# A change to a kernel

A Trainium2 kernel in raw Bass for eight cores. Each change is traced through the code before it is run; then its result is given, and at the end why.

## The inputs

From the reference program:

~~~python
D_MODEL = 1024
BATCH = 1
SEQ = 1024
DEPTH = 1
CTX_LEN = 256
GRID_W = 64
POOL_WIDTH = D_MODEL
POOL_GROUPS = 4
POOL_GROUP_DIM = POOL_WIDTH // POOL_GROUPS
POOL_WINDOWS = (2, 4, 8, 16)
N_HEADS = 16
QK_NOPE = 128
QK_ROPE = 64
V_DIM = 128
Q_LORA = 256
KV_LORA = 128
MLA_WIDTH = N_HEADS * V_DIM
ROPE_THETA = 10000.0
Q_BLOCK = 128
NORM_EPS = 1e-6
IN_SPLITS = (POOL_WIDTH, POOL_WIDTH, Q_LORA, KV_LORA + QK_ROPE, MLA_WIDTH, D_MODEL, D_MODEL)
IN_WIDTH = sum(IN_SPLITS)
kernel_name = "hybrid_pool_mla_prefix_dit_block"
_drawn_inputs = setup_inputs
def setup_inputs(seed: int = 0) -> dict:
    key = jax.random.key(seed)
    ks = jax.random.split(key, 20)
    f32 = jnp.float32
    n = lambda k, shape, s: jax.random.normal(k, shape, f32) * s
    return {
        "x": n(ks[0], (BATCH, SEQ, D_MODEL), 1.0),
        "c": n(ks[1], (BATCH, D_MODEL), 1.0),
        "ctx": n(ks[2], (BATCH, CTX_LEN, D_MODEL), 1.0),
        "c_ctx": n(ks[3], (D_MODEL,), 1.0),
        "ada_w": n(ks[4], (DEPTH, D_MODEL, 3 * D_MODEL), D_MODEL ** -0.5),
        "ada_b": n(ks[5], (DEPTH, 3 * D_MODEL), 0.02),
        "norm_g": 1.0 + n(ks[6], (DEPTH, D_MODEL), 0.05),
        "w_in": n(ks[7], (DEPTH, D_MODEL, IN_WIDTH), D_MODEL ** -0.5),
        "b_gate": n(ks[8], (DEPTH, 2 * D_MODEL), 0.02),
        "w_pool": n(ks[9], (DEPTH, POOL_GROUPS, POOL_GROUP_DIM, POOL_GROUP_DIM), POOL_GROUP_DIM ** -0.5),
        "pool_scale": 1.0 + n(ks[10], (DEPTH, POOL_WIDTH), 0.1),
        "q_norm_g": 1.0 + n(ks[11], (DEPTH, Q_LORA), 0.05),
        "w_qb": n(ks[12], (DEPTH, Q_LORA, N_HEADS * (QK_NOPE + QK_ROPE)), Q_LORA ** -0.5),
        "kv_norm_g": 1.0 + n(ks[13], (DEPTH, KV_LORA), 0.05),
        "w_kvb": n(ks[14], (DEPTH, KV_LORA, N_HEADS * (QK_NOPE + V_DIM)), KV_LORA ** -0.5),
        "w_proj_pool": n(ks[15], (DEPTH, POOL_WIDTH, D_MODEL), POOL_WIDTH ** -0.5),
        "w_proj_mla": n(ks[16], (DEPTH, MLA_WIDTH, D_MODEL), MLA_WIDTH ** -0.5),
        "w_out": n(ks[17], (DEPTH, D_MODEL, D_MODEL), D_MODEL ** -0.5),
        "final_g": 1.0 + n(ks[18], (D_MODEL,), 0.05),
    }
def setup_inputs(seed=0):
    import zlib
    import numpy as np
    out = dict(_drawn_inputs(seed))
    spreads = {}
    factors = {'ctx': 8.0,
     'ada_b': 4.093,
     'norm_g': 2.679,
     'b_gate': 8.0,
     'q_norm_g': 8.0,
     'kv_norm_g': 8.0}
    for name, (base, spread) in spreads.items():
        noise = np.random.default_rng([zlib.crc32(name.encode()), seed]).standard_normal(out[name].shape)
        drawn = base * np.exp(spread * noise) if base else spread * noise
        out[name] = __import__('jax').numpy.asarray(drawn.astype(out[name].dtype))
    for name, factor in factors.items():
        out[name] = (out[name] * factor).astype(out[name].dtype)
    return out
~~~

## The kernel

This version passes the check below. Parts that the changes do not touch are left out, as marked.

~~~python
from contextlib import ExitStack
import numpy as np
import concourse.bass as bass
from concourse import mybir
F32 = mybir.dt.float32
F32R = mybir.dt.float32r
BF16 = mybir.dt.bfloat16
ACT = mybir.ActivationFunctionType
ALU = mybir.AluOpType
AX_X = mybir.AxisListType.X
CORES = 8
P = 128
D = 1024
KT = D // P
SEQ = 1024
CTX = 256
XT = SEQ // P
CT = CTX // P
NKT = XT + CT
KEYS = NKT * P
BANK = 512
HEADS = 16
PAIRS = HEADS // 2
HG = 4
GROUP_COLS = HG * P
NOPE = 128
ROPE = 64
RH = ROPE // 2
VD = 128
QL = 256
QLT = QL // P
KVL = 128
KVW = KVL + ROPE
WINDOWS = (2, 4, 8, 16)
GROUPS = len(WINDOWS)
GD = D // GROUPS
HALO = max(WINDOWS) // 2
LO_ROWS = 32
HALO_ROWS = 2 * LO_ROWS
QKT = KT // 4
GRID_W = 64
EPS = 1e-6
SCALE = float(NOPE + ROPE) ** -0.5
O_U, O_GP, O_QA = 0, D, 2 * D
O_KV = O_QA + QL
O_GM = O_KV + KVW
O_MP = O_GM + HEADS * VD
O_MM = O_MP + D
V_C, V_CC, V_SC, V_SH, V_NG, V_QG = 0, 8, 16, 24, 32, 40
V_KG = 42
V_END = 43
PW = 2048
NR = 5
NH = 4
WARM_UP = 14
XB = 4
QUADS, QUAD = 4, P // 4
POOL_PARTS = 4
STEP_UNITS = [[("gm", 0)], [("mix", 0), ("gp", 0)], [("gp", 1)], [("gm", 1)], [("pp", 0)], [("pp", 1)],
              [("mp", 0)], [("pm", 0), ("pm", 1)], [("gm", 2)], [("mp", 1)], [("gm", 3)], [("pm", 2)], [("pm", 3)],
              [], [("mm", 0)], [("pm", 4), ("gate", 0), ("pm", 5), ("gate", 1)]]
TAIL_UNITS = [("mm", 1), ("pm", 6), ("pm", 7), ("wo", 0)]
HALVED = ("mm", 0)
UNIT_PIECES = {"gm": 2, "gp": 2, "mp": 2, "mm": 2, "pp": 2, "pm": 1, "mix": 1, "wo": 4, "gate": 0}
RAW_KINDS = ("scale", "shift", "x", "qn", "qr", "kb", "mix", "gate")
GATE_AFTER = {("gm", 3): 0, ("pm", 2): 1, ("pm", 3): 2, ("mm", 0): 3}
GATE_STEPS = (11, 12, 13, 14)
LATE_STEP = 12
FIRST_PIECES = [("scale", 0), ("scale", 1), ("scale", 2), ("scale", 3), ("x", 0), ("shift", 0), ("x", 1), ("x", 2),
                ("shift", 1), ("shift", 2), ("x", 3), ("shift", 3), ("x", 4), ("qa", 0), ("u", 0), ("qn", 0),
                ("qn", 1), ("qr", 0), ("u", 1), ("kb", 0), ("u", 2), ("u", 3)]
def stream_order():
    pieces = list(FIRST_PIECES)
    for units in STEP_UNITS + [TAIL_UNITS]:
        for kind, n in units:
            pieces += [(kind, n * UNIT_PIECES[kind] + j) for j in range(UNIT_PIECES[kind])]
            if (kind, n) in GATE_AFTER:
                pieces.append(("gate", GATE_AFTER[kind, n]))
    return pieces
PIECES = stream_order()
AT = {p: i for i, p in enumerate(PIECES)}
SPLIT = [p for p in PIECES if p[0] not in RAW_KINDS]
SPLIT_AT = {p: j for j, p in enumerate(SPLIT)}
CTX_WEIGHTS = (3, 4, 5, 6)
HIGH_AFTER = {8: [("qa", 0)]}
HALVES = [p for p in PIECES if p[0] in ("gm", "gp", "mp", "mm", "pp", "wo") and p[1] % UNIT_PIECES[p[0]] < (
    2 if p[0] == "wo" else 1)]
HALF_AT = {p: n for n, p in enumerate(HALVES)}
def unit_pieces(unit):
    kind, n = unit
    return [(kind, n * UNIT_PIECES[kind] + j) for j in range(UNIT_PIECES[kind])]
def step_pieces(h):
    units = STEP_UNITS[h] if h < HEADS else TAIL_UNITS if h == HEADS else []
    pieces = [p for u in units for p in unit_pieces(u) if p in SPLIT_AT]
    if HALVED in units:
        del pieces[0]
    if h + 1 < HEADS and HALVED in STEP_UNITS[h + 1]:
        pieces.append(unit_pieces(HALVED)[0])
    return pieces
POOL_LOW = {("qa", 0), ("u", 0), ("u", 1), ("u", 2)}
# ... lines 101 to 103 left out
def lo_on_pool(p):
    return p in POOL_LOW
LO_COUNT = {}
for _p in SPLIT:
    LO_COUNT[_p] = 1 + sum(1 for q in SPLIT[:SPLIT_AT[_p]] if lo_on_pool(q) == lo_on_pool(_p))
def out_pair(h):
    return (h - 3) // 2 if h >= 3 and h % 2 else None
def turn_group(h):
    return (h - 7) // 4 if h >= 7 and h % 4 == 3 else None
def w_uses():
    uses = [("kv", t) for t in range(NKT - 1)] + [("qa", 0), ("kv", NKT - 1)]
    uses += [("qnT", 0), ("u", 0), ("u", 1), ("qr", 0), ("qr", 1), ("u", 2), ("u", 3)]
    for h in range(HEADS):
        uses += opening_uses(h) + further_uses(h)
    return uses + [("o", PAIRS - 1), ("zT", 3), ("mm", 1), ("pm", 6), ("yT", 0), ("pm", 7), ("yT", 1)]
def opening_uses(h):
    if h == 1:
        return [("dT", 0), ("dT", 1)]
    if h == 4:
        return [("zpT", 0), ("zpT", 1)]
    return [] if turn_group(h) is None else [("zT", turn_group(h))]
def further_uses(h):
    uses = []
    if out_pair(h) is not None:
        uses.append(("o", out_pair(h)))
    for kind, n in STEP_UNITS[h]:
        if kind == "mix":
            uses += [(kind, 0), (kind, 1)]
        else:
            uses.append((kind, n))
    return uses
W_USES = w_uses()
W_AT = {u: n for n, u in enumerate(W_USES)}
W_BANK = [(n + (n > W_AT["o", PAIRS - 1]) + (n > W_AT["pm", 6])) % 2 for n in range(len(W_USES))]
def used_before(use):
    n = W_AT[use]
    return max((i for i in range(n) if W_BANK[i] == W_BANK[n]), default=None)
T_USES = [("x", n) for n in range(2 * NKT)] + [("win", n) for n in range(4)]
T_USES += [("qn", n) for n in range(HEADS // 4)] + [("q2", n) for n in range(HEADS // 4)]
T_AT = {u: n for n, u in enumerate(T_USES)}
T_PT = len(T_USES)
T_ELSEWHERE = [T_AT["win", n] for n in (2, 3)]
PT_CHUNKS = ((0, 4), (4, 8), (8, NKT))
LATENT_CHUNKS = PT_CHUNKS
L_KR = len(LATENT_CHUNKS)
L_Q = L_KR + NKT // 2
L_END = L_Q + HEADS // 4
SHIFT_AFTER = (4, 6, 7, 8)
END_PARTS = ((0, BANK), (BANK, BANK + BANK // 2), (BANK + BANK // 2, D))
S_CHUNKS = ((0, 512), (512, 1024), (1024, KEYS))
ROWS = [("mix", 0), ("mix", 1), ("mp", 0), ("mp", 1), ("mm", 0), ("mm", 1)]
ROW_AT = {r: n for n, r in enumerate(ROWS)}
TANH = [u for u in W_USES if u[0] in ("gm", "gp", "mp", "mm")]
TANH_AT = {u: n for n, u in enumerate(TANH)}
TURNED = [u for u in W_USES if u[0] in ("zT", "zpT", "yT")]
TURNED_AT = {u: n for n, u in enumerate(TURNED)}
TURNED_KINDS = ("zT", "zpT", "yT")
# ... lines 161 to 163 left out
    def __init__(self, engine, sem):
        self.engine, self.sem, self.n = engine, sem, 0
    def __call__(self, instruction):
        instruction.then_inc(self.sem, 1)
        self.n += 1
        self.engine.wait_ge(self.sem, self.n)
def mm3(nc, out, ah, al, bh, bl, first, last):
    nc.tensor.matmul(out, ah, bh, start=first, stop=False)
    nc.tensor.matmul(out, ah, bl, start=False, stop=False)
    return nc.tensor.matmul(out, al, bh, start=False, stop=last)
def build_program(nc, k):
    with ExitStack() as ctx:
        def sb(name, shape, dt=F32, place=ctx):
            return place.enter_context(nc.sbuf_tensor(name, shape, dt))
        def sem(name):
            return ctx.enter_context(nc.semaphore(name))
# ... lines 180 to 243 left out
        with ExitStack() as early:
# ... lines 245 to 258 left out
            xrL = sb("xrL", [P, D], F32R, early)
            xhH = sb("xhH", [P, D], F32R, early)
            win = sb("win", [P, 2, GROUPS * P], F32R, early)
            with ExitStack() as place:
                kvb = sb("kvb", [P, 2, KVW], place=place)
            qr = sb("qr", [P, HEADS, ROPE], place=early)
            qnT = sb("qnT", [P, QLT, P], place=early)
            with ExitStack() as place:
                junk = sb("junk", [P, D], BF16, place)
                qn = sb("qn", [P, QL], place=place)
                kvrow = sb("kvrow", [P, KVW], place=place)
            rtmp = sb("rtmp", [P, 4, XT, RH], place=early)
        E = sb("E", [P, KEYS])
        sg = sb("sg", [P, 2, GROUP_COLS])
        th = sb("th", [P, BANK])
        with ExitStack() as place:
            ptH = sb("ptH", [P, NKT, 2 * P], F32R, place)
            ptL = sb("ptL", [P, NKT, 2 * P], F32R, place)
        with ExitStack() as place:
            xo = sb("xo", [P, D], place=place)
            fg = sb("fg", [P, D], place=place)
            yTH = sb("yTH", [P, KT, P], F32R, place)
            yTL = sb("yTL", [P, KT, P], F32R, place)
            res = sb("res", [P, D], place=place)
            resg = sb("resg", [P, D], place=place)
        sb("pt_place", [P, 2 * NKT * 2 * P])
        z = sb("z", [P, GROUP_COLS])
        zTH = sb("zTH", [P, HG, P], F32R)
        zTL = sb("zTL", [P, HG, P], F32R)
        olat = sb("olat", [P, 2 * P])
        with ExitStack() as place:
            dT = sb("dT", [P, KT, P], place=place)
        with ExitStack() as place:
            zpTH = sb("zpTH", [P, KT, P], F32R, place)
            zpTL = sb("zpTL", [P, KT, P], F32R, place)
        gacc = sb("gacc", [P, D])
        gate = sb("gate", [P, D])
        ymla = sb("ymla", [P, D])
        ypool = sb("ypool", [P, D])
        mmt = pooled
        psS = ctx.enter_context(nc.psum_tensor("psS", [P, 3 * BANK], F32))
        psT = [ctx.enter_context(nc.psum_tensor(f"psT{b}", [P, BANK], F32)) for b in range(2)]
        psO = ctx.enter_context(nc.psum_tensor("psO", [P, BANK], F32))
        psW = [ctx.enter_context(nc.psum_tensor(f"psW{b}", [P, BANK], F32)) for b in range(2)]
        const_in = sem("const_in")
        kv_in = sem("kv_in")
        halo_in = sem("halo_in")
        win_in = sem("win_in")
        tab_in = sem("tab_in")
        wv_in = sem("wv_in")
        raw_in = [sem(f"raw_in{b}") for b in range(NR)]
        row_in = [sem(f"row_in{b}") for b in range(2)]
        gate_in = sem("gate_in")
        end_in = sem("end_in")
        out_done = sem("out_done")
        hi_rdy = sem("hi_rdy")
        lo_dve = sem("lo_dve")
        lo_pool = sem("lo_pool")
        half_ps = sem("half_ps")
        eps_rdy = sem("eps_rdy")
        ones_rdy = sem("ones_rdy")
        act_step = sem("act_step")
        dve_step = sem("dve_step")
        th_c_rdy = sem("th_c_rdy")
        cond_rdy = sem("cond_rdy")
        cond32_rdy = sem("cond32_rdy")
        pick_rdy = sem("pick_rdy")
        vt_in = sem("vt_in")
        rows_ps = sem("rows_ps")
        rows_rdy = sem("rows_rdy")
        ada_ps = sem("ada_ps")
        scale_rdy = sem("scale_rdy")
        shift_rdy = sem("shift_rdy")
        wg_rdy = sem("wg_rdy")
        wgH_rdy = sem("wgH_rdy")
        wgL_rdy = sem("wgL_rdy")
        ssq_rdy = sem("ssq_rdy")
        rms_rdy = sem("rms_rdy")
        xr_rdy = sem("xr_rdy")
        xrH_rdy = sem("xrH_rdy")
        xrL_rdy = sem("xrL_rdy")
        xhL_rdy = sem("xhL_rdy")
        t_ps = sem("t_ps")
        t_hi = sem("t_hi")
        t_free = sem("t_free")
        win_ps = sem("win_ps")
        win_free = sem("win_free")
        w_ps = sem("w_ps")
        w_free = sem("w_free")
        hT_ps = sem("hT_ps")
        hT_rdy = sem("hT_rdy")
        hTH_rdy = sem("hTH_rdy")
        hTL_rdy = sem("hTL_rdy")
        gtH_rdy = sem("gtH_rdy")
        kvb_ps = sem("kvb_ps")
        kvrow_rdy = sem("kvrow_rdy")
        kv_rdy = sem("kv_rdy")
        lsq_rdy = sem("lsq_rdy")
        lss_rdy = sem("lss_rdy")
        lrms_rdy = sem("lrms_rdy")
        cn_rdy = sem("cn_rdy")
        ctokH_rdy = sem("ctokH_rdy")
        ctokL_rdy = sem("ctokL_rdy")
        kr_rdy = sem("kr_rdy")
        krH_rdy = sem("krH_rdy")
        krL_rdy = sem("krL_rdy")
        l_ps = sem("l_ps")
        l_act = sem("l_act")
        l_dve = sem("l_dve")
        qrms_rdy = sem("qrms_rdy")
        qr_rdy = sem("qr_rdy")
        q2H_rdy = sem("q2H_rdy")
        q2L_rdy = sem("q2L_rdy")
        s_ps = sem("s_ps")
        nmax_rdy = sem("nmax_rdy")
        e_rdy = sem("e_rdy")
        pv_ps = sem("pv_ps")
        olat_rdy = sem("olat_rdy")
        th_rdy = sem("th_rdy")
# ... lines 378 to 390 left out
        def raw(p):
            return wraw[:, AT[p] % NR, :]
        def lo(p):
            return wlo[:, AT[p] % NR, :]
        def hi(p):
            return whi[:, SPLIT_AT[p] % NH, :]
        def wait_raw(eng, p):
            eng.wait_ge(raw_in[AT[p] % NR], 16 * (AT[p] // NR + 1))
        def wait_lo(eng, p):
            eng.wait_ge(lo_pool if lo_on_pool(p) else lo_dve, LO_COUNT[p])
# ... lines 401 to 415 left out
        def wait_th(eng, i):
            if i:
                kind, n = use = TANH[i - 1]
                if kind == "gm":
                    eng.wait_ge(w_free, W_AT[use] + 1)
                elif kind == "mm":
                    eng.wait_ge(th_rdy, i)
                else:
                    eng.wait_ge(zp_rdy if kind == "gp" else mp_rdy, n + 1)
        def x_tile(t):
            return raw(("x", t // 2))[:, (t % 2) * D:(t % 2 + 1) * D]
        def bank(use):
            return psW[W_BANK[W_AT[use]]]
        def turned_tiles(use):
            kind, n = use
            if kind == "zT":
                return zTH[:], zTL[:]
            return [t[:, 4 * n:4 * n + 4, :] for t in ((zpTH, zpTL) if kind == "zpT" else (yTH, yTL))]
        def s_bank(b):
            return psS[:, b * BANK:(b + 1) * BANK]
        def end_bank(i):
            c0, c1 = END_PARTS[i]
            return s_bank(i)[:, 0:c1 - c0]
        def turned_rows(m):
            place = (psO[:], psW[0][:], psW[1][:], s_bank(2))[m] if m < 4 else psO[:]
            return place[:, 0:2 * QKT]
        def window_bank(n):
            if n in (2, 3):
                return s_bank(n % 2)
            return (psW if n in (4, 5) else psT)[n % 2][:]
        def window_sums(n, kt):
            return window_bank(n)[:, kt % 2 * 2 * P:(kt % 2 + 1) * 2 * P].rearrange("p (g n) -> p g n", g=2)
        def low_part(engine, p, parts=1):
            engine.wait_ge(hi_rdy, SPLIT_AT[p] + 1)
            step = PW // parts
            for c in range(0, PW, step):
                cols = slice(c, c + step)
                last = engine.tensor_tensor(lo(p)[:, cols], raw(p)[:, cols], hi(p)[:, cols].bitcast(F32), ALU.subtract)
            return last
        def l_dve_count(u):
            return min(u + 1, L_KR) + max(0, u + 1 - L_Q)
        @block.sync
        def _(sp):
            def piece(p):
                i = AT[p]
                if i >= NR:
                    kind, j = old = PIECES[i - NR]
                    if kind == "x":
                        sp.wait_ge(t_ps, 4 * (j + 1))
                        sp.wait_ge(ssq_rdy, 2 * (j + 1) + (j > 0))
                        if j == 0:
                            sp.wait_ge(xr_rdy, 1)
                    elif kind == "gate":
                        sp.wait_ge(gate_used, 2 * (j + 1))
                    else:
                        wait_used(sp, old)
                source = k.xk[p[1]] if p[0] == "x" else k.stream[STREAM_AT[p]]
                sp.dma_start(raw(p), source).then_inc(raw_in[i % NR], 16)
            def row_of(r):
                n = ROW_AT[r]
                if n == 0:
                    sp.wait_ge(hTL_rdy, 1)
                if n >= 2:
                    sp.wait_ge(w_free, W_AT[ROWS[n - 2]] + 1)
                sp.dma_start(row[:, n % 2, :], k.rows[n:n + 1, :].to_broadcast([P, BANK])).then_inc(row_in[n % 2], 16)
            sp.dma_start(vt[:], k.vt).then_inc(vt_in, 16)
            for p in PIECES:
                if p == ("scale", 2):
                    sp.dma_start(ident[:], k.ident).then_inc(const_in, 16)
                    sp.dma_start(wkv[:], k.wkv).then_inc(kv_in, 16)
                if p == ("x", 2):
                    sp.dma_start(xh[0:HALO_ROWS, :], k.xh).then_inc(halo_in, 16)
                if p == ("qr", 0):
                    sp.dma_start(kcs[:], k.kcs).then_inc(tab_in, 16)
                    sp.dma_start(cinv[:], k.cinv).then_inc(tab_in, 16)
                if p == ("gm", 2):
                    sp.wait_ge(l_ps, L_END)
                    sp.dma_start(wv[:], k.wv).then_inc(wv_in, 16)
                if p == ("mix", 0):
                    row_of(("mix", 0))
                    row_of(("mix", 1))
                if p[0] in ("mp", "mm") and p[1] % 2 == 0:
                    row_of((p[0], p[1] // 2))
                if p == ("gate", 3):
                    wait_used(sp, ("pp", 3))
                    sp.dma_start(gate[:], k.gate_b.to_broadcast([P, D])).then_inc(gate_in, 16)
                piece(p)
            sp.wait_ge(pv_ps, PAIRS)
            sp.dma_start(xo[:], k.xk[0][:, 0:D]).then_inc(end_in, 16)
            sp.dma_start(fg[:], k.final_g.to_broadcast([P, D])).then_inc(end_in, 16)
            for c, half_rdy in enumerate((out0_rdy, out1_rdy)):
                sp.wait_ge(half_rdy, 1)
                cc = slice(c * BANK, (c + 1) * BANK)
                sp.dma_start(k.out[:, cc], resg[:, cc]).then_inc(out_done, 16)
            sp.wait_ge(out_done, 32)
        @block.gpsimd
        def _(pool):
            def low(p):
                if p in SPLIT_AT and lo_on_pool(p):
                    low_part(nc.gpsimd, p, POOL_PARTS).then_inc(lo_pool, 1)
            nc.gpsimd.memset(ones[:], 1.0).then_inc(ones_rdy, 1)
            pool.wait_ge(xrH_rdy, 1)
            pool.dma_start(win[:], k.win).then_inc(win_in, 16)
            nc.gpsimd.tensor_tensor(xrL[:], xr[:], xrH[:].bitcast(F32), ALU.subtract).then_inc(xrL_rdy, 1)
            low(("qa", 0))
            low(("u", 0))
            low(("u", 1))
            pool.wait_ge(ctokH_rdy, 1)
            nc.gpsimd.tensor_tensor(ctokL[:], cn[:], ctokH[:].bitcast(F32), ALU.subtract).then_inc(ctokL_rdy, 1)
            half = HEADS // 2
            pool.wait_ge(q2H_rdy, 1)
            nc.gpsimd.tensor_tensor(q2[:, 0:half, 1, :], qr[:, 0:half, :], q2[:, 0:half, 0, :].bitcast(F32),
                                    ALU.subtract).then_inc(q2L_rdy, 1)
            low(("u", 2))
            for h in range(HEADS + 1):
                for p in step_pieces(h):
                    low(p)
        @block.scalar
        def _(act):
            settle = Settled(act, act_step)
            def copy(out, x, scale=1.0):
                return nc.scalar.activation(out, x, ACT.Copy, scale=scale)
            def high(p):
                j = SPLIT_AT[p]
                wait_raw(act, p)
                if j >= NH:
                    wait_used(act, SPLIT[j - NH])
                copy(hi(p), raw(p)).then_inc(hi_rdy, 1)
            def ada_rows(m):
                act.wait_ge(rows_ps, m + 1)
                j = m % 4
                if m == 4:
                    act.wait_ge(ada_ps, 4)
                copy(ada_row[:, j * GD:(j + 1) * GD], s_bank(j % 2 if m < 4 else 2)[:, 0:GD]).then_inc(rows_rdy, 1)
            def turned_x(n):
                act.wait_ge(t_ps, n + 1)
                if n >= XB:
                    act.wait_ge(w_ps, (n - XB) // 2 + 1)
                copy(xTH[:, n % XB, :], psT[n % 2][:]).then_inc(t_hi, 1)
            def windowed(pair):
                for n in range(4 * pair, 4 * pair + 4):
                    if pair:
                        act.wait_ge(win_ps, n - 3)
                    else:
                        act.wait_ge(t_ps, T_AT["win", n] + 1)
                    if pair and n == 4:
                        act.wait_ge(w_ps, W_AT["u", 1] + 1)
                    for kt in (n % 4 * 2, n % 4 * 2 + 1):
                        nc.scalar.activation(gtH[:, :, kt, :], window_sums(n, kt), ACT.Identity, scale=gain[:, kt, 0:1]
                                             ).then_inc(gtH_rdy, 1)
            def latents_out(u):
                act.wait_ge(l_ps, u + 1)
                t0, t1 = LATENT_CHUNKS[u]
                copy(cTH[:, t0 * P:t1 * P], s_bank(u % 3)[:, 0:(t1 - t0) * P]).then_inc(l_act, 1)
            act.wait_ge(vt_in, 16)
            nc.scalar.activation(th_c[:].rearrange("p a j -> p j a"),
                                 vt[:, V_C:V_C + 2 * KT].rearrange("p (j a) -> p j a", j=2), ACT.Tanh, scale=0.5
                                 ).then_inc(th_c_rdy, 1)
            act.wait_ge(eps_rdy, 1)
            nc.scalar.activation(frms[:, 2:3], eps[:], ACT.Sqrt)
# ... lines 576 to 585 left out
            def square(t):
# ... lines 587 to 590 left out
                else:
                    act.wait_ge(halo_in, 16)
                    rows = HALO_ROWS
                    src = xh[0:rows, :]
                n = t + (t > 1) if t < NKT else 2
# ... lines 596 to 599 left out
            def root(t0, n, done):
                act.wait_ge(ssq_rdy, done)
                rows = P if t0 < NKT else HALO_ROWS
                nc.scalar.activation(rms[0:rows, t0:t0 + n], ssq[0:rows, t0:t0 + n], ACT.Sqrt, scale=1.0 / D,
                                     bias=eps[0:rows, 0:1]).then_inc(rms_rdy, 1)
# ... lines 605 to 669 left out
            def exponent(h):
                act.wait_ge(nmax_rdy, h + 1)
                if h:
                    act.wait_ge(t_ps, T_PT + 3 * h)
                nc.scalar.activation(E[:], psS[:, 0:KEYS], ACT.Exp, bias=nmax[:, h:h + 1], accum_out=sums[:, h:h + 1]
                                     ).then_inc(e_rdy, 1)
# ... lines 676 to 678 left out
            def turned_weights(h, c):
                t0, t1 = PT_CHUNKS[c]
                n = 3 * h + c
                act.wait_ge(t_ps, T_PT + n + 1)
                if h >= 2 and h % 2 == 0 and c == 0:
                    act.wait_ge(pv_ps, h // 2)
                copy(ptH[:, t0:t1, (h % 2) * P:(h % 2 + 1) * P],
                     psT[(T_PT + n) % 2][:, 0:(t1 - t0) * P].rearrange("p (a n) -> p a n", n=P)).then_inc(t_hi, 1)
            def latent_out(pair):
                act.wait_ge(pv_ps, pair + 1)
                if pair:
                    act.wait_ge(w_ps, W_AT["o", pair - 1] + 1)
                nc.scalar.activation(olat[:], psO[:, 0:2 * P], ACT.Identity, scale=kgh[:, 0:1]).then_inc(olat_rdy, 1)
            def turned(use):
                act.wait_ge(w_ps, W_AT[use] + 1)
                copy(turned_tiles(use)[0], bank(use)[:].rearrange("p (a n) -> p a n", n=P)).then_inc(turnedH, 1)
            def tanh_of(use):
                kind, n = use
                if kind in ("mp", "mm"):
                    act.wait_ge(w_free, W_AT[use] + 1)
                    src = th[:]
                else:
                    wait_th(act, TANH_AT[use])
                    act.wait_ge(w_ps, W_AT[use] + 1)
                    src = bank(use)[:]
                dst = mmt[:, n * BANK:(n + 1) * BANK] if kind == "mm" else th[:]
                nc.scalar.activation(dst, src, ACT.Tanh, scale=0.5).then_inc(th_rdy, 1)
            def work(use):
                if use[0] in ("gm", "gp", "mp", "mm"):
                    tanh_of(use)
                elif use in TURNED_AT:
                    turned(use)
# ... lines 711 to 761 left out
        def _(dve):
            settle = Settled(dve, dve_step)
            tt, stt, ts = nc.vector.tensor_tensor, nc.vector.scalar_tensor_tensor, nc.vector.tensor_scalar
            def sub_hi(out, x, h):
                return tt(out, x, h.bitcast(F32), ALU.subtract)
            def low(p):
                if p in SPLIT_AT and not lo_on_pool(p):
                    low_part(nc.vector, p).then_inc(lo_dve, 1)
# ... lines 770 to 783 left out
            def turned_x(n):
                dve.wait_ge(t_hi, n + 1)
                sub_hi(xTL[:, n % XB, :], psT[n % 2][:], xTH[:, n % XB, :]).then_inc(t_free, 1)
# ... lines 787 to 804 left out
            def gained_weights(m):
                if m == 0:
                    dve.wait_ge(kv_in, 16)
                j, q = m // 4, slice(m % 4 * QKT, (m % 4 + 1) * QKT)
                tt(wg[:, q, :], wkv[:, q, :], gain[:, q, j:j + 1].to_broadcast([P, QKT, KVW]), ALU.mult
                   ).then_inc(wg_rdy, 1)
            def gained_low(m):
                q = slice(m % 4 * QKT, (m % 4 + 1) * QKT)
                dve.wait_ge(wgH_rdy, m + 1)
                w = wx if m < 4 else wc
                sub_hi(w[:, q, 1, :], wg[:, q, :], w[:, q, 0, :]).then_inc(wgL_rdy, 1)
# ... lines 816 to 822 left out
            def latents_of(t):
                dve.wait_ge(w_ps, W_AT["kv", t] + 1)
                ps = bank(("kv", t))
                settle(ts(kv[:, t, :], ps[:, 0:KVW], rstd[:, t:t + 1], None, ALU.mult))
                stt(out=kv[:, t, :], in0=ps[:, KVW:2 * KVW], scalar=rstd[:, t:t + 1], in1=kv[:, t, :], op0=ALU.mult,
                    op1=ALU.add).then_inc(w_free, 1)
            def windowed(pair):
                for n in range(4 * pair, 4 * pair + 4):
                    dve.wait_ge(gtH_rdy, 2 * n + 2)
                    for kt in (n % 4 * 2, n % 4 * 2 + 1):
                        last = stt(out=gtL[:, :, kt, :], in0=window_sums(n, kt), scalar=gain[:, kt, 0:1],
                                   in1=gtH[:, :, kt, :].bitcast(F32), op0=ALU.mult, op1=ALU.subtract)
                    last.then_inc(win_free if pair else t_free, 1)
            def own_tokens(j):
                dve.wait_ge(shift_rdy, j + 1)
                for kt in range(j * QKT, (j + 1) * QKT):
                    last = ts(hT[:, kt, :], psS[:, kt * P:(kt + 1) * P], gain[:, kt, 0:1], mod_shift[:, kt, 0:1],
                              ALU.mult, ALU.add)
                if j == 3:
                    last.then_inc(hT_rdy, 1)
            def inverse_rms(t0, n):
                rows = P if t0 < NKT else HALO_ROWS
                settle(nc.vector.reciprocal(rstd[0:rows, t0:t0 + n], rms[0:rows, t0:t0 + n]))
            for n in range(2, 6):
# ... lines 847 to 853 left out
            for t in range(2, NKT):
# ... lines 855 to 867 left out
                if t == 7:
                    rows = slice(0, HALO_ROWS)
                    dve.wait_ge(rms_rdy, 2)
                    inverse_rms(NKT, 1)
                    settle(ts(xh[rows, :], xh[rows, :], rstd[rows, NKT:NKT + 1], None, ALU.mult))
                    settle(nc.vector.tensor_copy(xhH[rows, :], xh[rows, :]))
                    r = slice(LO_ROWS, HALO_ROWS)
                    sub_hi(xhH[r, :], xh[r, :], xhH[r, :]).then_inc(xhL_rdy, 1)
                if t == 2:
                    continue
# ... lines 878 to 902 left out
            def query(n):
                dve.wait_ge(t_ps, T_AT["qn", n] + 1)
                nc.vector.tensor_copy(qnope[:, 4 * n:4 * n + 4, :],
                                      psT[T_AT["qn", n] % 2][:].rearrange("p (a n) -> p a n", n=P)).then_inc(t_free, 1)
            def branch_in(g):
                dve.wait_ge(w_ps, W_AT["u", g] + 1)
                ts(pooled[:, g * GD:(g + 1) * GD], bank(("u", g))[:, 0:GD], cinv[:, g:g + 1], None, ALU.mult
                   ).then_inc(w_free, 1)
# ... lines 911 to 956 left out
            def query_low(n):
                dve.wait_ge(l_act, L_Q + n + 1)
                stt(out=qtL[:, 4 * n:4 * n + 4, :], in0=s_bank((L_Q + n) % 3).rearrange("p (a n) -> p a n", a=4),
                    scalar=vt[:, V_KG:V_KG + 1], in1=qtH[:, 4 * n:4 * n + 4, :].bitcast(F32), op0=ALU.mult,
                    op1=ALU.subtract).then_inc(l_dve, 1)
            def query_rotary(n):
                dve.wait_ge(t_ps, T_AT["q2", n] + 1)
                nc.vector.tensor_copy(q2T[:, 4 * n:4 * n + 4, :],
                                      psT[T_AT["q2", n] % 2][:].rearrange("p (a n) -> p a n", n=P)).then_inc(t_free, 1)
# ... lines 966 to 978 left out
            def maximum(h):
                dve.wait_ge(s_ps, h + 1)
                nc.vector.tensor_reduce(nmax[:, h:h + 1], psS[:, 0:KEYS], AX_X, ALU.max, negate=True
                                        ).then_inc(nmax_rdy, 1)
            maximum(0)
# ... lines 984 to 987 left out
            def turned_weights(h, c):
                t0, t1 = PT_CHUNKS[c]
                n = 3 * h + c
                dve.wait_ge(t_hi, 2 * NKT + n + 1)
                cols = slice((h % 2) * P, (h % 2 + 1) * P)
                sub_hi(ptL[:, t0:t1, cols], psT[(T_PT + n) % 2][:, 0:(t1 - t0) * P].rearrange(
                    "p (a n) -> p a n", n=P), ptH[:, t0:t1, cols]).then_inc(t_free, 1)
            def wait_row(r):
                n = ROW_AT[r]
                dve.wait_ge(row_in[n % 2], 16 * (n // 2 + 1))
                return row[:, n % 2, :]
            def evacuate(use):
# ... lines 1000 to 1013 left out
                elif kind in TURNED_KINDS:
                    dve.wait_ge(turnedH, TURNED_AT[use] + 1)
                    H, L = turned_tiles(use)
# ... lines 1017 to 1049 left out
            def gate_sum(j):
                wait_raw(dve, ("gate", j))
                for a in range(2):
                    w, c = raw(("gate", j))[:, a * D:(a + 1) * D], cond[:, 2 * j + a, 0:1]
                    if j == 0 and a == 0:
                        wait_used(dve, ("pp", 3))
                        ts(gacc[:], w, c, None, ALU.mult).then_inc(gate_used, 1)
                        continue
                    dve.wait_ge(gate_used, 2 * j + a)
                    stt(out=gacc[:], in0=w, scalar=c, in1=gacc[:], op0=ALU.mult, op1=ALU.add).then_inc(gate_used, 1)
            def gated_pool(c):
                dve.wait_ge(th_rdy, TANH_AT["mp", c] + 1)
                cc = slice(c * BANK, (c + 1) * BANK)
                stt(out=ypool[:, cc], in0=th[:], scalar=1.0, in1=ypool[:, cc], op0=ALU.add, op1=ALU.mult
                    ).then_inc(mp_rdy, 1)
# ... lines 1065 to 1089 left out
            def merged_base(c):
                cc = slice(c * BANK, (c + 1) * BANK)
                dve.wait_ge(th_rdy, TANH_AT["mm", c] + 1)
                settle(stt(out=ymla[:, cc], in0=mmt[:, cc], scalar=1.0, in1=ymla[:, cc], op0=ALU.add, op1=ALU.mult))
                tt(ypool[:, cc], ypool[:, cc], ymla[:, cc], ALU.add).then_inc(base_rdy, 1)
            def merged(c):
                cc, use = slice(c * BANK, (c + 1) * BANK), ("pm", 6 + c)
                dve.wait_ge(base_rdy, c + 1)
                dve.wait_ge(w_ps, W_AT[use] + 1)
                stt(out=ymla[:, cc], in0=mmt[:, cc], scalar=1.0, in1=bank(use)[:], op0=ALU.add, op1=ALU.mult
                    ).then_inc(w_free, 1)
                dve.wait_ge(w_free, W_AT[use] + 1)
                tt(ymla[:, cc], ymla[:, cc], ypool[:, cc], ALU.add).then_inc(y_rdy, 1)
# ... lines 1103 to 1129 left out
        def _(pe):
            mm = nc.tensor.matmul
            def turn(out, x):
                return nc.tensor.transpose(out, x, ident[:])
            def w_bank(use):
                n = used_before(use)
                if n is not None:
                    pe.wait_ge(w_free, n + 1)
                return bank(use)
            def t_bank(n):
                if n >= 2:
                    before = n - 4 if n - 2 in T_ELSEWHERE else n - 2
                    pe.wait_ge(t_free, before + 1)
                return psT[n % 2]
            def l_bank(u):
                if u >= 3:
                    pe.wait_ge(l_act, u - 2)
                    pe.wait_ge(l_dve, l_dve_count(u - 3))
                return s_bank(u % 3)
            def turn_rows(m):
                pe.wait_ge(rows_rdy, m + 1)
                if m == 0:
                    pe.wait_ge(pick_rdy, 1)
                if m > 4:
                    pe.wait_ge(shift_rdy, m - 4)
                for i in range(QKT):
                    o = m % 4 * QKT + i
                    last = mm(turned_rows(m)[:, 2 * i:2 * (i + 1)], ada_row[:, o * P:(o + 1) * P], pick[:], start=True,
                              stop=True)
                last.then_inc(ada_ps, 1)
            def ada(m):
# ... lines 1161 to 1172 left out
                if 0 < m < 4:
                    turn_rows(m - 1)
            pe.wait_ge(ones_rdy, 1)
            for _ in range(WARM_UP):
                mm(psT[1][:, 0:P], ones[:].to_broadcast([P, P]), ones[:].to_broadcast([P, P]), start=True, stop=True)
            for m in range(4):
                ada(m)
            def latents_of(t):
                if t:
                    pe.wait_ge(wgL_rdy, 4 if t < XT else 8)
                pe.wait_ge(t_free, 2 * t + 2)
                w = wx if t < XT else wc
                ps = w_bank(("kv", t))
                for kt in range(KT):
                    if t == 0 and kt % QKT == 0:
                        pe.wait_ge(wgL_rdy, kt // QKT + 1)
                    b, f = (2 * t + kt // 4) % XB, slice(kt % 4 * P, (kt % 4 + 1) * P)
                    mm(ps[:, 0:2 * KVW], xTH[:, b, f], w[:, kt].rearrange("p a n -> p (a n)"), start=(kt == 0),
                       stop=False)
                    last = mm(ps[:, 0:KVW], xTL[:, b, f], w[:, kt, 0, :], start=False, stop=(kt == KT - 1))
                last.then_inc(w_ps, 1)
            def turn_tokens(t):
                wait_raw(pe, ("x", t // 2))
                for half in range(2):
                    ps = t_bank(2 * t + half)
                    for f in range(4):
                        kt = 4 * half + f
                        last = turn(ps[:, f * P:(f + 1) * P], x_tile(t)[:, kt * P:(kt + 1) * P])
                    last.then_inc(t_ps, 1)
            pe.wait_ge(const_in, 16)
            turn_tokens(0)
            turn_rows(3)
            turn_tokens(1)
            for t in range(2, NKT):
                latents_of(t - 2)
                if t - 1 in SHIFT_AFTER:
                    turn_rows(4 + SHIFT_AFTER.index(t - 1))
                if t == 4:
                    pe.wait_ge(xr_rdy, 1)
                    for kt in range(KT):
                        last = turn(psS[:, kt * P:(kt + 1) * P], xr[:, kt * P:(kt + 1) * P])
                    last.then_inc(hT_ps, 1)
                turn_tokens(t)
                if t in SHIFT_AFTER:
                    ada(4 + SHIFT_AFTER.index(t))
            latents_of(NKT - 2)
            def windowed(n):
                pair = n // 4
                if n in (0, 1):
                    t_bank(T_AT["win", n])
                if n == 4:
                    pe.wait_ge(w_free, W_AT["qr", 1] + 1)
                if n in (6, 7):
                    pe.wait_ge(t_free, T_AT["q2", n - 4] + 1)
                ps = window_bank(n)
                for i in range(2):
                    kt = n % 4 * 2 + i
                    c, q = slice(kt * P, (kt + 1) * P), slice(2 * pair * P, 2 * (pair + 1) * P)
                    out = ps[:, 2 * i * P:2 * (i + 1) * P]
                    mm(out, xrH[:, c], win[:, 0, q], start=True, stop=False)
                    mm(out, xrL[:, c], win[:, 0, q], start=False, stop=False)
                    last = mm(out, xhH[0:HALO_ROWS, c], win[0:HALO_ROWS, 1, q], start=False, stop=True)
                last.then_inc(win_ps if pair else t_ps, 1)
            def branch_in(g):
                p = ("u", g)
                wait_lo(pe, p)
                if g < 2:
                    pe.wait_ge(t_free, T_AT["win", 3] + 1)
                else:
                    pe.wait_ge(win_free, 4)
                ps = w_bank(p)
                for kt in range(KT):
                    w = slice(kt * GD, (kt + 1) * GD)
                    last = mm3(nc, ps[:, 0:GD], gtH[:, g % 2, kt, :], gtL[:, g % 2, kt, :], hi(p)[:, w], lo(p)[:, w],
                               kt == 0, kt == KT - 1)
                last.then_inc(w_ps, 1)
            pe.wait_ge(shift_rdy, 4)
            for kt in range(KT):
                last = mm(psO[0:2, 0:KVW], mod_shift[:, kt, :], wkv[:, kt, :], start=(kt == 0), stop=(kt == KT - 1))
            last.then_inc(kvb_ps, 1)
            p = ("qa", 0)
            wait_lo(pe, p)
            pe.wait_ge(hTL_rdy, 1)
            ps = w_bank(p)
            for kt in range(KT):
                w = slice(kt * QL, (kt + 1) * QL)
                last = mm3(nc, ps[:, 0:QL], hTH[:, kt, :], hTL[:, kt, :], hi(p)[:, w], lo(p)[:, w], kt == 0,
                           kt == KT - 1)
            last.then_inc(w_ps, 1)
            pe.wait_ge(kvrow_rdy, 1)
            for j in range(2):
                last = mm(s_bank(2)[:, j * KVW:(j + 1) * KVW], ident[0:2, j:j + 1].to_broadcast([2, P]),
                          kvrow[0:2, :], start=True, stop=True)
            last.then_inc(kvb_ps, 1)
            latents_of(NKT - 1)
            ps = w_bank(("qnT", 0))
            pe.wait_ge(w_free, W_AT["qa", 0] + 1)
            for i in range(QLT):
                last = turn(ps[:, i * P:(i + 1) * P], qn[:, i * P:(i + 1) * P])
            last.then_inc(w_ps, 1)
            pe.wait_ge(xrL_rdy, 1)
            pe.wait_ge(xhL_rdy, 1)
            pe.wait_ge(win_in, 16)
            for n in range(4):
                windowed(n)
            def turn_latents():
                pe.wait_ge(cn_rdy, 1)
                for u in range(L_KR):
                    ps = l_bank(u)
                    t0, t1 = LATENT_CHUNKS[u]
                    for t in range(t0, t1):
                        last = turn(ps[:, (t - t0) * P:(t - t0 + 1) * P], cn[:, t, :])
                    last.then_inc(l_ps, 1)
            pe.wait_ge(w_free, W_AT["qnT", 0] + 1)
            for n in range(HEADS // 4):
                p = ("qn", n // 2)
                wait_raw(pe, p)
                ps = t_bank(T_AT["qn", n])
                for i in range(4):
                    for kt in range(QLT):
                        c = kt * D + (4 * (n % 2) + i) * NOPE
                        last = mm(ps[:, i * P:(i + 1) * P], raw(p)[:, c:c + NOPE], qnT[:, kt, :], start=(kt == 0),
                                  stop=(kt == QLT - 1))
                last.then_inc(t_ps, 1)
                if n == 3:
                    turn_latents()
                if n % 2:
                    branch_in(n // 2)
            p = ("qr", 0)
            wait_raw(pe, p)
            for c in range(2):
                ps = w_bank(("qr", c))
                for kt in range(QLT):
                    last = mm(ps[:], qnT[:, kt, :], raw(p)[:, kt * D + c * BANK:kt * D + (c + 1) * BANK],
                              start=(kt == 0), stop=(kt == QLT - 1))
                last.then_inc(w_ps, 1)
            pe.wait_ge(krL_rdy, 1)
            for u in range(L_KR, L_Q):
                ps = l_bank(u)
                t0 = 2 * (u - L_KR)
                for i, part in enumerate((krH, krL)):
                    for t in range(2):
                        o = 2 * i + t
                        last = turn(ps[:, o * P:(o + 1) * P],
                                    part[:, t0 + t, :, :].rearrange("p a b -> p (a b)").bitcast(F32))
                last.then_inc(l_ps, 1)
            p = ("kb", 0)
            wait_raw(pe, p)
            for n in range(HEADS // 4):
                ps = l_bank(L_Q + n)
                pe.wait_ge(t_free, T_AT["qn", n] + 1)
                for i in range(4):
                    h = 4 * n + i
                    last = mm(ps[:, i * P:(i + 1) * P], raw(p)[:, h * KVL:(h + 1) * KVL], qnope[:, h, :], start=True,
                              stop=True)
                last.then_inc(l_ps, 1)
            pe.wait_ge(q2L_rdy, 2)
            for n in range(HEADS // 4):
                ps = t_bank(T_AT["q2", n])
                for i in range(4):
                    last = turn(ps[:, i * P:(i + 1) * P],
# ... lines 1334 to 1338 left out
            def scores(h):
# ... lines 1340 to 1345 left out
                for c0, c1 in S_CHUNKS:
                    out, c = psS[:, c0:c1], slice(c0, c1)
                    mm(out, qtH[:, h, :], cTH[:, c], start=True, stop=False)
                    mm(out, qtH[:, h, :], cTL[:, c], start=False, stop=False)
                    mm(out, qtL[:, h, :], cTH[:, c], start=False, stop=False)
                    mm(out, q2T[:, h, :], k2H[:, c], start=False, stop=False)
                    last = mm(out, q2T[:, h, :], k2L[:, c], start=False, stop=True)
                last.then_inc(s_ps, 1)
            scores(0)
            branch_in(2)
            branch_in(3)
            def turn_weights(h, chunks):
                pe.wait_ge(e_rdy, h + 1)
                for c in chunks:
                    t0, t1 = PT_CHUNKS[c]
                    ps = t_bank(T_PT + 3 * h + c)
                    for t in range(t0, t1):
                        last = turn(ps[:, (t - t0) * P:(t - t0 + 1) * P], E[:, t * P:(t + 1) * P])
                    last.then_inc(t_ps, 1)
            def values(pair):
                pe.wait_ge(t_free, T_PT + 6 * (pair + 1))
                if pair:
                    pe.wait_ge(olat_rdy, pair)
                else:
                    pe.wait_ge(ctokL_rdy, 1)
                for t in range(NKT):
                    last = mm3(nc, psO[:, 0:2 * P], ctokH[:, t, :], ctokL[:, t, :], ptH[:, t, :], ptL[:, t, :], t == 0,
                               t == NKT - 1)
                last.then_inc(pv_ps, 1)
            def outputs(pair):
                if pair == 0:
                    pe.wait_ge(wv_in, 16)
                ps = w_bank(("o", pair))
                pe.wait_ge(olat_rdy, pair + 1)
                for j in range(2):
                    last = mm(ps[:, j * P:(j + 1) * P], olat[:, j * P:(j + 1) * P], wv[:, 2 * pair + j, :], start=True,
                              stop=True)
                last.then_inc(w_ps, 1)
            def turn_four(use, x, c0):
                ps = w_bank(use)
                for i in range(4):
                    last = turn(ps[:, i * P:(i + 1) * P], x[:, c0 + i * P:c0 + (i + 1) * P])
                last.then_inc(w_ps, 1)
            def project(use, H, L, tiles=range(KT)):
                kind, n = use
                ps = w_bank(use)
                for kt in tiles:
                    a, f = kt // 4, kt % 4
                    p = (kind, 2 * n + a)
                    if f == 0:
                        wait_lo(pe, p)
                    w = slice(f * BANK, (f + 1) * BANK)
                    last = mm3(nc, ps[:], H[:, kt, :], L[:, kt, :], hi(p)[:, w], lo(p)[:, w], kt == 0, kt == KT - 1)
                    if f == 3:
                        last.then_inc(half_ps if a == 0 else w_ps, 1)
            def project_group(use, heads=range(HG)):
                n = use[1]
                wait_lo(pe, use)
                pe.wait_ge(w_free, W_AT["zT", n // 2] + 1)
                ps = w_bank(use)
                for f in heads:
                    w = slice(f * BANK, (f + 1) * BANK)
                    last = mm3(nc, ps[:], zTH[:, f, :], zTL[:, f, :], hi(use)[:, w], lo(use)[:, w], f == 0, f == HG - 1)
                if HG - 1 in heads:
                    last.then_inc(w_ps, 1)
            def work(use):
# ... lines 1412 to 1437 left out
                elif kind == "gate":
                    pe.wait_ge(gate_used, KT)
                    pe.wait_ge(ones_rdy, 1)
                    ps = w_bank(use)
                    mm(ps[:], ones[:].to_broadcast([P, P]), gacc[:, n * BANK:(n + 1) * BANK], start=True,
                       stop=True).then_inc(w_ps, 1)
                elif kind == "pm":
                    project_group(use)
# ... lines 1446 to 1495 left out
STREAMED = [p for p in PIECES if p[0] != "x"]
STREAM_AT = {p: n for n, p in enumerate(STREAMED)}
def rope_tables():
    half = ROPE // 2
    inv = (1.0 / (np.float32(10000.0) ** (np.arange(0, half, 2, dtype=np.float32) / np.float32(half)))
           ).astype(np.float32)
    t = np.arange(SEQ)
    ang = np.concatenate([(t // GRID_W).astype(np.float32)[:, None] * inv,
                          (t % GRID_W).astype(np.float32)[:, None] * inv], axis=1)
    return np.cos(ang).astype(np.float32), np.sin(ang).astype(np.float32)
def windows(core):
    own = np.arange(core * P, (core + 1) * P)
    halo = np.concatenate([own[0] - HALO + np.arange(HALO), own[-1] + 1 + np.arange(HALO)])
    win = np.zeros((P, 2, GROUPS, P), np.float32)
    inv = np.zeros((P, GROUPS), np.float32)
    for g, w in enumerate(WINDOWS):
        a, b = np.clip(own - w // 2, 0, SEQ), np.clip(own + w // 2, 0, SEQ)
        inside = (own[:, None] >= a) & (own[:, None] < b)
        win[:, 0, g] = inside - np.diag(b - a)
        edge = (halo[:, None] >= a) & (halo[:, None] < b)
        win[0:2 * HALO, 1, g] = edge
        win[LO_ROWS:LO_ROWS + 2 * HALO, 1, g] = edge
        inv[:, g] = (1.0 / (b - a)).astype(np.float32)
    return win.reshape(P, 2, GROUPS * P), inv
def feature_tiles(w, t0, n, c0, width):
    part = w[t0 * P:(t0 + n) * P, c0:c0 + width]
    return part.reshape(n, P, width).transpose(1, 0, 2).reshape(P, n * width)
def kernel(x, c, ctx, c_ctx, ada_w, ada_b, norm_g, w_in, b_gate, w_pool, pool_scale, q_norm_g, w_qb,
# ... lines 1524 to 1577 left out
    for core in range(CORES):
        order = [(core + i) % XT for i in range(XT)]
        tiles = [x[t * P:(t + 1) * P] for t in order] + [ctx[t * P:(t + 1) * P] for t in range(CT)]
        xh = np.zeros((HALO_ROWS, D), np.float32)
        for r in (0, LO_ROWS):
            for i in range(HALO):
# ... lines 1584 to 1586 left out
                if after < SEQ:
                    xh[r + HALO + i] = x[after]
        win, cinv = windows(core)
        kcs = np.stack([np.stack([table[t * P:(t + 1) * P] for t in order], axis=1) for table in (cos, sin)], axis=1)
        own = {"xk": np.stack(tiles).reshape(NKT // 2, 2, P, D).transpose(0, 2, 1, 3).reshape(NKT // 2, P, 2 * D),
               "xh": xh, "win": win, "cinv": cinv, "kcs": kcs}
        in_maps.append({"in_" + n: np.ascontiguousarray(a) for n, a in {**shared, **own}.items()})
    nc = bacc.Bacc("TRN2", target_bir_lowering=False, num_devices=1)
    k = Chip()
    for n, a in in_maps[0].items():
        k.__dict__[n[3:]] = nc.dram_tensor(n, a.shape, F32, kind="ExternalInput").ap()
    k.out = nc.dram_tensor("out", (P, D), F32, kind="ExternalOutput").ap()
# ... lines 1599 to 1602 left out
~~~

## The check

Each version is built for the chip and then run in the instruction-level simulator with its race detector on. The run must end, and the outputs must be finite and agree with the reference within bounds. A version can fail by a data race, a semaphore race, a deadlock, NaN or inf, wrong values, a read of memory that it has not written, or a refusal by the build. The simulator fills memory that was never written with NaN and refuses most reads of bytes that still belong to an earlier tile.

## Change 1, to the kernel above

~~~diff
--- before.py
+++ after.py
@@ -316,6 +316,7 @@
         lo_pool = sem("lo_pool")
         half_ps = sem("half_ps")
         eps_rdy = sem("eps_rdy")
+        xh_zero = sem("xh_zero")
         ones_rdy = sem("ones_rdy")
         act_step = sem("act_step")
         dve_step = sem("dve_step")
@@ -514,6 +515,9 @@
                 if p in SPLIT_AT and lo_on_pool(p):
                     low_part(nc.gpsimd, p, POOL_PARTS).then_inc(lo_pool, 1)
             nc.gpsimd.memset(ones[:], 1.0).then_inc(ones_rdy, 1)
+            pool.wait_ge(ones_rdy, 1)
+            nc.gpsimd.memset(xhH[HALO_ROWS:P, :].bitcast(F32), 0.0).then_inc(xh_zero, 1)
+            pool.wait_ge(xh_zero, 1)
             pool.wait_ge(xrH_rdy, 1)
             pool.dma_start(win[:], k.win).then_inc(win_in, 16)
             nc.gpsimd.tensor_tensor(xrL[:], xr[:], xrH[:].bitcast(F32), ALU.subtract).then_inc(xrL_rdy, 1)
@@ -1231,7 +1235,7 @@
                     out = ps[:, 2 * i * P:2 * (i + 1) * P]
                     mm(out, xrH[:, c], win[:, 0, q], start=True, stop=False)
                     mm(out, xrL[:, c], win[:, 0, q], start=False, stop=False)
-                    last = mm(out, xhH[0:HALO_ROWS, c], win[0:HALO_ROWS, 1, q], start=False, stop=True)
+                    last = mm(out, xhH[:, c], win[:, 1, q], start=False, stop=True)
                 last.then_inc(win_ps if pair else t_ps, 1)
             def branch_in(g):
                 p = ("u", g)
@@ -1272,6 +1276,7 @@
             last.then_inc(w_ps, 1)
             pe.wait_ge(xrL_rdy, 1)
             pe.wait_ge(xhL_rdy, 1)
+            pe.wait_ge(xh_zero, 1)
             pe.wait_ge(win_in, 16)
             for n in range(4):
                 windowed(n)
~~~

### Trace

1. The diff, in order.
 - `xh_zero = sem("xh_zero")`: one new semaphore.
 - Pool stream: a wait on `ones_rdy`, a memset of `xhH[HALO_ROWS:P, :].bitcast(F32)` to 0.0 that increments `xh_zero`, then a wait on `xh_zero`.
 - PE `windowed(n)`: the third matmul widens from partitions 0..63 to 0..127 of `xhH[:, c]` and `win[:, 1, q]`.
 - PE, before `windowed(0)`: `pe.wait_ge(xh_zero, 1)`.

2. Who writes every byte the wider matmul reads? For `xhH`, LO_ROWS = 32, so HALO_ROWS = 64. DVE writes rows 0..63 by `tensor_copy(xhH[rows, :], xh[rows, :])`, and rows 32..63 again by `sub_hi(xhH[r, :], ...)`, which increments `xhL_rdy`. Rows 64..127 come only from the new memset, over all 1024 columns. The columns read run from c = 0..127 at kt = 0, through 384..511 at kt = 3, to 896..1023 at kt = 7. All 128 partitions are therefore written.

3. Is the other operand defined in rows 64..127? `win` is `[P, 2, GROUPS * P]`, and `pool.dma_start(win[:], k.win)` fills all of it. On the host, `win = np.zeros((P, 2, GROUPS, P))`; slot 1 receives edges at rows 0..15 (2*HALO = 16) and rows 32..47. Rows 64..127 of slot 1 are zero. The added contraction is 0 times 0 over 64 rows, which is finite and adds nothing. Pair 0 uses q = 0..255 and pair 1 uses q = 256..511; both lie inside 512.

4. Does PE read after the memset? PE waits `xhL_rdy` 1, `xh_zero` 1 and `win_in` 16 before `windowed(0)`. `xh_zero` has one increment, attached to the memset itself. The Trainium skill states that on GPSIMD an instruction's completion means its writes have landed on all eight cores. The later calls of `windowed`, for pair 1, follow on the same queue, so the wait covers n = 0..7.

5. Can the memset collide with DVE's writes to `xhH`? DVE touches partitions 0..63 and Pool 64..127, with no byte in common. `sub_hi` reads rows 32..63 only. Contention for the shared SBUF ports delays work and does not change bytes.

6. Can the Pool waits hang? `ones_rdy` reaches 1 by the memset just before it, and `xh_zero` by the new memset. Neither depends on another engine. After them come `xrH_rdy`, the `win` DMA and the `xrL` subtraction in their old order. PE's new wait needs only that early Pool work, so no cycle arises. `xh_zero` has a single producer and a final value of 1, so neither wait can be met by a different increment.

7. Does an earlier or later tensor share rows 64..127 of `xhH`? It is entered on `early`, beside `xrL` and `win`, so tensors still open on that stack are disjoint. `kvb`, closed in its own `place`, is allocated after `win`, hence past these bytes. Later tensors such as `E` and `ptH` can reuse the space once `early` closes. Rows 0..63 were already read by the same matmul, and a tensor such as `E` spans all 128 partitions, so a wait that protects the low rows protects the high ones: the first exponent follows `nmax_rdy`, which follows `s_ps` from `scores(0)`, issued on PE after the windows. For pair 1, whose calls are not printed, `branch_in(2)` waits `win_free` 4. The memset is ordered before them through `xh_zero` and PE. What lines 245 to 258 allocate is left out; a closed `place` there could lie under `xhH`, and the earlier memset would matter to it. No printed line shows one.

8. Are the operands legal? Memset is a GPSIMD operation and its target is SBUF. It starts at partition 64 and covers 64. F32 and F32R are both 4 bytes, so the bitcast keeps shape and alignment. The value 0.0 is exact in either format. This is, however, the only printed write to an F32R tile through an F32 view; the others write it as F32R. The Trainium skill does not say whether a producer's dtype is checked.

9. PSUM and space. `out` remains `[128, 256]`, in the same banks, and start and stop are unchanged, so accumulation is as before. No SBUF tensor is added, and one semaphore is a small growth.

10. Weighing: the riskiest new access is PE's read of `xhH` rows 64..127, closed by the memset and `pe.wait_ge(xh_zero, 1)`. The remaining doubts are the F32 view written into an F32R tile and the unprinted allocations. The printed lines give zero added products and complete ordering, so the forecast is a pass.

Verdict before the run: it passes the check (chance of passing: 66 in 100).

### Result

The version passed the check. It also gave the right result on a Trainium2 chip.

## Why change 1 passed

A near version failed with a data race:

~~~text
RaceCondition: Serialization hazard (Pool instruction with Q7 core 4 writing SBUF partitions 64-79 then Pool instruction with Q7 core 0 writing SBUF partitions 64-79): the earlier instruction is Pool instruction #5 and engine Pool is only synchronized with Pool instructions through #4 when the current instruction issues; two Q7 cores both reading, or both writing, the same 16 SBUF partitions at the same time can corrupt data and hang the Pool engine (seen on trn2 hardware). Make the Pool engine wait for the earlier instruction's completion before it issues the current one.
Earlier instruction:
[cut]
~~~

From that version to this one:

~~~diff
--- before.py
+++ after.py
@@ -516,5 +516,7 @@
                     low_part(nc.gpsimd, p, POOL_PARTS).then_inc(lo_pool, 1)
             nc.gpsimd.memset(ones[:], 1.0).then_inc(ones_rdy, 1)
+            pool.wait_ge(ones_rdy, 1)
             nc.gpsimd.memset(xhH[HALO_ROWS:P, :].bitcast(F32), 0.0).then_inc(xh_zero, 1)
+            pool.wait_ge(xh_zero, 1)
             pool.wait_ge(xrH_rdy, 1)
             pool.dma_start(win[:], k.win).then_inc(win_in, 16)
~~~

The easiest place to break was the Pool queue. The added `nc.gpsimd.memset(xhH[HALO_ROWS:P, :].bitcast(F32), 0.0)` starts at partition 64, and the Q7 cores are counted from an operand's start partition. Core 0 therefore writes 64-79 there, while core 4 writes those partitions in an instruction that starts at 0. The Trainium skill's GPSIMD page says consecutive Pool instructions are not a barrier between cores; the message adds that two cores writing the same 16 partitions can corrupt data and hang Pool.

The near version lacks both Pool waits. Its message has core 4 writing 64-79, then core 0. The `xhH` memset is the only printed Pool instruction that starts at 64, and `memset(ones[:], 1.0)` is the only one printed before it on that queue, so the pair is the `ones` memset followed by the `xhH` memset. `pool.wait_ge(ones_rdy, 1)` separates that pair. `pool.wait_ge(xh_zero, 1)` separates the reverse pair, the `xhH` memset and the later `tensor_tensor(xrL[:], ...)`, where core 0 and then core 4 write 64-79. No run shows that wait removed alone (not run). `pool.wait_ge(xrH_rdy, 1)` concerns another producer and does not show the memset complete.

For the values, rows 64 to 127 of `xhH` and of `win` slot 1 are both zero, and PE's `wait_ge(xh_zero, 1)` and `wait_ge(win_in, 16)` cover its wider read.

The trace in hindsight. Steps 2, 3 and 4 carried the forecast, covering the zero products and PE's waits, but they missed the main risk. Step 6 examined the two Pool waits only for a hang, and step 5 compared the memset only with DVE. No step asked which Q7 cores serve partitions 64 to 127 in neighbouring Pool instructions, so step 10's "complete ordering" was not established on Pool. Step 10 also named PE's read as the riskiest new access, where the near version failed at the Pool memset's write.

Step 4's "follow on the same queue" for pair 1 and step 7's reuse argument rest on calls and allocations left out. The pass settles the build's acceptance of the F32 view in step 8, and shows that no such overlap harmed this run.

To carry over. When a Pool compute instruction starting at partition 64 is added among ones starting at 0, map each Q7 core to its partitions and check for a completion wait on both sides, not only for the consumer on PE.
